# A change to a kernel

A Trainium2 kernel in raw Bass. Each change is traced through the code before it is run; then its result is given, and at the end why.

## The inputs

From the reference program:

~~~python
D_MODEL = 1024
BATCH = 1
SEQ = 256
DEPTH = 2
CTX_LEN = 256
GRID_W = 64
W_FOURIER = D_MODEL // 2
N_FOURIER_GROUPS = 4
W_SSM = D_MODEL // 2
SSM_GROUP = 16
N_SSM_GROUPS = W_SSM // SSM_GROUP
SSM_STATE = 64
DT_MIN = 1e-3
DT_MAX = 1e-1
D_FF = ((8 * D_MODEL // 3 + 255) // 256) * 256
N_EXPERTS = 8
TOP_K = 2
D_FF_EXPERT = 7 * D_MODEL // 2
N_DENSE = (DEPTH + 1) // 2
N_MOE = DEPTH // 2
OFF_SSM = W_FOURIER
OFF_GA = W_FOURIER + W_SSM
OFF_GB = OFF_GA + D_MODEL
IN_COLS = OFF_GB + D_MODEL
EPS = 1e-6
POS_BASE = 10000.0
kernel_name = 'fourier_s5_gated_moe_diffusion_block'
~~~

The reference program's inputs, by name, type and shape:

~~~text
x: float32 [1, 256, 1024]
c: float32 [1, 1024]
ctx: float32 [1, 256, 1024]
c_ctx: float32 [1024]
w_mod: float32 [2, 1024, 6144]
b_mod: float32 [2, 6144]
norm1_g: float32 [2, 1024]
norm2_g: float32 [2, 1024]
w_in: float32 [2, 1024, 3072]
w_four: float32 [2, 512, 1024]
ssm_a_re: float32 [2, 2, 32, 64]
ssm_a_im: float32 [2, 2, 32, 64]
ssm_log_dt: float32 [2, 2, 32]
ssm_b_re: float32 [2, 2, 32, 64, 16]
ssm_b_im: float32 [2, 2, 32, 64, 16]
ssm_c_re: float32 [2, 2, 32, 16, 64]
ssm_c_im: float32 [2, 2, 32, 16, 64]
ssm_d: float32 [2, 512]
w_glu_a: float32 [2, 512, 1024]
w_glu_b: float32 [2, 512, 1024]
w_out: float32 [2, 1024, 1024]
ffn_w_gate: float32 [1, 1024, 2816]
ffn_w_up: float32 [1, 1024, 2816]
ffn_w_down: float32 [1, 2816, 1024]
moe_w_router: float32 [1, 1024, 8]
moe_b_router: float32 [1, 8]
moe_w_gate: float32 [1, 8, 1024, 3584]
moe_w_up: float32 [1, 8, 1024, 3584]
moe_w_down: float32 [1, 8, 3584, 1024]
final_g: float32 [1024]
~~~

## The kernel

This version passes the check below. Parts that the changes do not touch are left out, as marked.

~~~python
from contextlib import ExitStack
import numpy as np
import concourse.bass as bass
from concourse import mybir
F32 = mybir.dt.float32
F32R = mybir.dt.float32r
I32 = mybir.dt.int32
U32 = mybir.dt.uint32
ALU = mybir.AluOpType
ACT = mybir.ActivationFunctionType
AX = mybir.AxisListType
P = 128
D = 1024
KD = D // P
CTX = 256
SEQ = 256
NT = CTX + SEQ
DEPTH = 2
WF = 512
MB = WF // P
CHUNK = 8
NCH = NT // CHUNK
ST = 64
SG = 16
# ... lines 25 to 33 left out
SLOT = 4096
NLAG = 2 * CHUNK - 1
GW = NLAG * SG
ADA_TILES = 12 * DEPTH
MOD_BATCH = (4, 8, 12, ADA_TILES)
FFN_MOD = 12
ITS = 2 * MB
# ... lines 41 to 72 left out
def program(nc, a, out, bps, cks, gds, uds, yds):
    top = ExitStack()
    with top:
        def sem(name):
            return top.enter_context(nc.semaphore(name))
        def sb(stack, name, shape, dt=F32):
            return stack.enter_context(nc.sbuf_tensor(name, shape, dt))
        ps = top.enter_context(nc.psum_tensor("ps", [P, 8, 512], F32))
        con = sb(top, "con", [P, C_N])
        hT = sb(top, "hT", [P, KD, NT])
# ... lines 83 to 100 left out
        raw_in = sem("raw_in")
        params_in = sem("params_in")
        landed = [sem(f"landed{i}") for i in range(RING)]
        dve_step = sem("dve_step")
# ... lines 105 to 112 left out
        powers_made = sem("powers_made")
        bw_stored = sem("bw_stored")
        c_made = sem("c_made")
        b_masked = sem("b_masked")
        cw_stored = [sem(f"cw_stored{i}") for i in range(2)]
        lags_done = sem("lags_done")
        g_made = sem("g_made")
        g_stored = sem("g_stored")
# ... lines 121 to 125 left out
        sq_ready = sem("sq_ready")
# ... lines 127 to 138 left out
        mix_ready = sem("mix_ready")
# ... lines 140 to 150 left out
        def side(keys):
            for n, key in enumerate(keys):
                b = 4 + n % 4
                bank_of[key] = (b, uses[b])
                uses[b] += 1
                if key[0] == "lag":
                    lag_at[key] = ITS * key[1] + 4 * key[2] + 3
                else:
                    side_order.append(key)
        def blocks_of(l, names):
            return [(n, l, m) for n in names for m in range(4 if n in ("u", "f") else 8)]
        dense([("ss", 0, 0)] + blocks_of(0, ("u", "ga", "f", "gb", "ya", "glub", "glua", "out")) + [("ss", 0, 1)], (0, 1))
        side([("turn", 0, n, r) for n in range(ITS) for r in range(2)])
        side([("lag", 0, mh) for mh in range(2)])
        side([("E", 0, m, d) for m in range(4) for d in range(2)])
        side([("dft1", 0, m, t) for m in range(4) for t in range(4)]
             + [("dft2", 0, m, s) for m in range(4) for s in range(2)])
        side([("Y", 0, mh, c) for mh in range(2) for c in range(2)])
        side([("turn", 1, n, r) for n in range(ITS) for r in range(2)])
        side([("lag", 1, mh) for mh in range(2)])
        ffn_keys = []
        for part, size in enumerate(PARTS):
# ... lines 173 to 184 left out
        def place(key):
            b, n = bank_of[key]
            if key in dense_at:
                return ps[:, b, :], dense_done, bank_free[b], dense_at[key], n
            if key in lag_at:
                return ps[:, b, :], lags_done, bank_free[b], lag_at[key], n
            return ps[:, b, :], side_done, bank_free[b], side_at[key], n
        def bank_for(pe, key):
            bank, _, free, _, n = place(key)
# ... lines 194 to 196 left out
        def arrived(eng, key):
            bank, done, free, i, _ = place(key)
            eng.wait_ge(done, i + 1)
            return bank, free
        def taken(eng, key):
            _, _, free, _, n = place(key)
            eng.wait_ge(free, n + 1)
        ffn_tiles = []
        for part, size in enumerate(PARTS):
            first = part * PARTS[0] // 2
            ffn_tiles += [("ffn_gu", 0, n) for n in range(first, first + size // 2)]
# ... lines 208 to 220 stand in the diff
        stream += [("w_glu_b", 1, 0), ("w_glu_a", 1, 0), ("w_out", 1, 0), ("w_out", 1, 1)]
        moves = stream
        stream = [k for k in stream if k[0] not in ("pack", "toep", "ys")]
        stream_at = {k: i for i, k in enumerate(stream)}
# ... lines 225 to 262 left out
        aT = sb(early, "aT", [P, KD, NT])
        ring = [sb(early, f"ring{i}", [P, SLOT]) for i in range(RING)]
        silu_c = sb(early, "silu_c", [P, KD, 2])
        mid = ExitStack()
        mix = ExitStack()
        zt = sb(mix, "zt", [P, CHUNK, 2, 32])
        lam1 = sb(mix, "lam1", [P, 2, 2 * 32])
# ... lines 270 to 275 stand in the diff
        pack = sb(mix, "pack", [P, MB, NT])
        GR = sb(mix, "GR", [P, 2 * SLOT])
        G2 = GR[:, 0:SLOT].rearrange("p (k t) -> p k t", k=KD)
# ... lines 279 to 284 left out
        zint = sb(par, "zint", [P, 2 * 32], I32)
        par.close()
# ... lines 287 to 294 stand in the diff
        CW0 = sb(work, "CW0", [P, 2, 4, (CHUNK + 1) * SG])
        LB0 = sb(work, "LB0", [P, 4, 2, 32])
        Gs = sb(work, "Gs", [P, 2, GW])
        work.close()
        stage = sb(mix, "stage", [P, MB, NT])
# ... lines 300 to 336 left out
        S = sb(moe, "S", [P, 2, P])
# ... lines 338 to 384 left out
        def _(sp):
            sp.dma_start(silu_c[:], a["cT"]).then_inc(cond_in, 16)
            sp.dma_start(con[:, :], a["con"]).then_inc(inputs_in, 16)
            def ring_load(key):
                n = stream_at[key]
                if n == RING:
                    for t, name in ((bmod, "bmod"), (gains, "gains"), (dskip, "dskip"), (wrt, "wrt"), (brt, "brt")):
                        sp.dma_start(t[:], a[name]).then_inc(inputs_in, 16)
# ... lines 393 to 403 stand in the diff
                        sp.wait_ge(mod_rows_done, before[2] + 1)
                    else:
                        _, done, _, at, _ = place(last_use[before])
                        sp.wait_ge(done, at + 1)
                src = tile_src(key)
                sp.dma_start(ring[n % RING][:, 0:src.shape[-1]], src).then_inc(landed[n % RING], 16)
            def pack_load(l):
                sp.wait_ge(u_stored, 16 * 4 * (l + 1))
# ... lines 412 to 415 left out
            def toep_load(l):
                sp.wait_ge(g_stored, 16 * 2 * (l + 1))
                for m in range(4):
                    _, done, _, at, _ = place(("dft2", l, m, 1))
                    sp.wait_ge(done, at + 1)
# ... lines 421 to 424 left out
            def ys_move(l, mh):
# ... lines 426 to 430 left out
                for j in range(CHUNK):
                    sp.dma_start(dv.rearrange("m (g p) (j c) -> j p (m g) c", p=SG, j=CHUNK)[j],
                                 yv[SG * j:SG * j + SG]).then_inc(y_stored[mh], 16)
                sp.wait_ge(y_stored[mh], 16 * CHUNK * (l + 1))
                sp.dma_start(pack[:, 2 * mh:2 * mh + 2, 0:CHUNK * n], dv.rearrange("m p c -> p m c")).then_inc(ys_in, 16)
# ... lines 436 to 448 left out
            def experts(pas):
                with sp.Fori(0, NE) as e:
                    x = e + NE * pas
                    for t in range(MRING, TILES + MRING):
                        sp.wait_ge(low_done, x * (2 * TILES) + 2 * (t - MRING) + 2)
# ... lines 454 to 457 left out
            sp.wait_ge(dense_done, dense_at[("out", DEPTH - 1, 7)] + 1)
# ... lines 459 to 461 left out
            sp.wait_ge(mlanded[MRING - 1], 16 * (NE * TILES // MRING + 1))
            sp.wait_ge(count_ready, 1)
            most = sp.value_load(cnti[0:1, 0:1], min_val=0, max_val=SEQ)
            with sp.If(most > P):
                experts(1)
                sp.wait_ge(mlanded[MRING - 1], 16 * (2 * NE * TILES // MRING + 1))
            sp.wait_ge(out_ready, 1)
            sp.dma_start(out, fin).then_inc(out_stored, 16)
            sp.wait_ge(out_stored, 16)
        @block.scalar
        def _(act):
            steps = [0]
            def link(ins):
                steps[0] += 1
                ins.then_inc(act_step, 1)
                act.wait_ge(act_step, steps[0])
            for t, n in ((zi, "lam"), (ldt, "ldt")):
                act.dma_start(t[:], a[n]).then_inc(table_in, 16)
            act.dma_start(hT[:], a["xT"]).then_inc(params_in, 16)
            act.dma_start(aT[:, :, 0:SEQ], a["pos"]).then_inc(params_in, 16)
            act.dma_start(raw[:].rearrange("p a r c h -> p (a r c h)"), a["bc"][0]).then_inc(raw_in, 16)
            act.wait_ge(cond_in, 16)
            nc.scalar.activation(silu_c[:], silu_c[:], ACT.Silu).then_inc(silu_c_ready, 1)
            def mod_rows(t):
                act.wait_ge(mod_rows_done, t + 1)
                if t >= 2:
# ... lines 488 to 494 stand in the diff
                    act.wait_ge(u_stored, 16 * 4)
# ... lines 496 to 504 stand in the diff
                                         scale=con[:, C_MC + c:C_MC + c + 1]).then_inc(b_masked, 1)
            def turned(l, n):
                mh, q = n // 4, n % 4
                if l == 1 and n:
                    act.wait_ge(bw_stored, 16 * n)
# ... lines 510 to 514 left out
                if l == 1:
                    for r in range(2):
                        taken(act, ("turn", l, n, r))
# ... lines 518 to 524 stand in the diff
                              CWs[b][:].rearrange("p r g c -> p (r g) c")[:, :, o:o + P]).then_inc(cw_stored[b], 16)
            def store_lags(l, mh):
                act.wait_ge(g_made, 2 * l + mh + 1)
                act.dma_start(gds[l, 2 * mh:2 * mh + 2].rearrange("m p c -> p m c"), Gs[:]).then_inc(g_stored, 16)
            def stage_u(l, m):
# ... lines 530 to 536 stand in the diff
                taken(act, key)
                act.dma_start(uds[l, m], stage[:, m, :]).then_inc(u_stored, 16)
            def stage_y(l, mh):
                n = NCH - HALF_C * l
                for c in range(2):
                    bank, free = arrived(act, ("Y", l, mh, c))
                    if mh == 0 and c == 0 and l == 0:
                        act.wait_ge(cw_stored[0], 16 * 4)
                        act.wait_ge(g_stored, 16 * 2)
# ... lines 546 to 561 left out
            def weights_high(i):
                if i >= len(ffn_tiles):
                    return
                if i >= 2:
                    _, done, _, at, _ = place(last_use[ffn_tiles[i - 2]])
                    act.wait_ge(done, at + 1)
                n_ = stream_at[ffn_tiles[i]]
                act.wait_ge(landed[n_ % RING], 16 * (n_ // RING + 1))
                w_ = tile_src(ffn_tiles[i]).shape[-1]
                nc.scalar.activation(FWH[i % 2][:, 0:w_], ring[n_ % RING][:, 0:w_], ACT.Copy).then_inc(w_high, 1)
# ... lines 572 to 574 left out
            def shift(l, n_):
                lo = CTX if (l, n_) == (1, 1) else 0
                split = (l, n_) == (0, 1)
                for kk in range(KD):
                    act.wait_ge(a_block, KD * (2 * l + n_) + kk + 1)
# ... lines 580 to 584 left out
            for l in range(DEPTH):
                t0 = CTX * l
# ... lines 587 to 596 left out
                if l == 0:
                    for k in range(4):
                        evac(("ga", l, k), G[:, k, t0:NT], ACT.Sigmoid, n)
                        turned(0, 2 * k)
                        turned(0, 2 * k + 1)
                        if k == 1:
                            mod_rows(5)
# ... lines 604 to 626 stand in the diff
                for m in range(4):
                    for s in range(l, 2):
                        evac(("dft2", l, m, s), uF[:, m, s * 256:s * 256 + 256], cols=256)
# ... lines 630 to 643 stand in the diff
                        store_reads(1, m)
                        if m in (5, 7):
# ... lines 646 to 653 stand in the diff
                root("ss", l, 1)
                shift(l, 1)
                if l == 0:
                    ahead = 2
                    for part, size in enumerate(PARTS):
                        m0 = part * PARTS[0]
                        for m in range(m0, m0 + size):
# ... lines 661 to 664 left out
                                hidden_high(m - 1, m0)
                            if m % 2:
# ... lines 667 to 679 stand in the diff
            nc.scalar.activation(wt[:, :, 1:2], wt[:, :, 0:1], ACT.Exp).then_inc(weights_exp, 1)
# ... lines 681 to 691 left out
            def take_high(pas, e, what, dst):
                b, _, u = misc_use(pas, e, what)
                act.wait_ge(misc_done, u + 1)
                nc.scalar.activation(dst, ps[:, 6 + b, :], ACT.Copy).then_inc(misc_high, 1)
            def take_weights(pas, e, par):
                b, _, u = misc_use(pas, e, ("W", 0))
                act.wait_ge(misc_done, u + 1)
                nc.scalar.activation(SWT[:, par, :], ps[:, 6 + b, 0:SEQ], ACT.Copy).then_inc(misc_taken[b], 1)
# ... lines 700 to 741 left out
        def _(dve):
            V = nc.vector
            steps = [0]
            def link(ins):
                steps[0] += 1
                ins.then_inc(dve_step, 1)
                dve.wait_ge(dve_step, steps[0])
# ... lines 749 to 758 stand in the diff
            def exp_to(dst, x, n, r, w, ti, cols):
# ... lines 760 to 762 left out
                link(V.tensor_scalar(n[:, c], n[:, c], 1.4426950408889634, BIG, ALU.mult, ALU.add))
# ... lines 764 to 824 left out
            link(V.tensor_tensor(z[3], z[3], z[7], ALU.add))
            link(V.tensor_tensor(wv[:, 0, :], z[3], d1, ALU.mult))
            link(V.tensor_tensor(z[3], li, are, ALU.mult))
# ... lines 828 to 833 stand in the diff
                A_r, A_i = zt[:, k0 - 1:k1, 0, :], zt[:, k0 - 1:k1, 1, :]
# ... lines 835 to 843 left out
            def tables(l):
# ... lines 845 to 848 left out
                V.tensor_copy(L8[:, 0:2, :], zt[:, CHUNK - 1])
# ... lines 850 to 858 stand in the diff
                wr, wi = (wv[:, r, 32 * l:32 * l + 32].unsqueeze(2).to_broadcast([P, 32, SG]) for r in range(2))
                br, bi = raw[:, 0, 0], raw[:, 0, 1]
# ... lines 861 to 865 left out
                V.tensor_tensor(bi, x3, x4, ALU.add).then_inc(bbar_ready, 1)
# ... lines 867 to 885 left out
            def in_powers(l, n):
                d, b, back = n % 2, (n % 2 if l == 0 else 0), 2 - l
                c0 = 8 * (n // 2) + 4 * d
                if n >= back:
                    for r in range(2):
                        _, done, _, at, _ = place(("turn", l, n - back, r))
                        dve.wait_ge(done, at + 1)
                v = BPs[b][:].rearrange("p r g (j h) -> p r g j h", h=SG)
                j0 = 0 if d else CHUNK - 1
                for r in range(2):
                    V.tensor_copy(v[:, r, :, j0, :], raw[:, 0, r, c0:c0 + 4, :])
                js = slice(1, CHUNK) if d else slice(0, CHUNK - 1)
                ks = list(range(1, CHUNK)) if d else list(range(CHUNK - 1, 0, -1))
# ... lines 899 to 905 stand in the diff
                        dve.wait_ge(u_stored, 16 * 4)
# ... lines 907 to 915 stand in the diff
                V.tensor_scalar(v[:, 1, :, q0, :], raw[:, 1, 1, c0:c0 + 4, :], -1.0, None, ALU.mult)
                qs = slice(1, CHUNK + 1) if d else slice(0, CHUNK)
                ks = list(range(1, CHUNK + 1)) if d else list(range(CHUNK, 0, -1))
                spread(l, n, 1, [v[:, r, :, qs, :] for r in range(2)], ks).then_inc(c_made, 1)
                dve.wait_ge(c_made, ITS * l + n + 1)
            def lag_rows(l, mh):
                key = ("lag", l, mh)
                if 2 * l + mh:
                    dve.wait_ge(g_stored, 16 * (2 * l + mh))
                bank, free = arrived(dve, key)
                V.tensor_copy(Gs[:].rearrange("p m c -> p (m c)"), bank[:, 0:2 * GW]).then_inc(free, 1)
                taken(dve, key)
                o = SG * (CHUNK - 1)
                for m in range(2):
                    last = V.scalar_tensor_tensor(Gs[:, m, o:o + SG], con[:, C_E16:C_E16 + SG],
                                                  dskip[:, l, 2 * mh + m:2 * mh + m + 1], Gs[:, m, o:o + SG],
                                                  ALU.mult, ALU.add)
                last.then_inc(g_made, 1)
            def mod_columns(n_):
                lo, hi = (MOD_BATCH[n_ - 1] if n_ else 0), MOD_BATCH[n_]
                dve.wait_ge(mod_cols_done, hi)
                V.tensor_tensor(modf[:, 4 * lo:4 * hi, :],
                                ps[:, 3, 8 * lo:8 * hi].rearrange("p (a c) -> p a c", c=2),
                                bmodf[:, 4 * lo:4 * hi].unsqueeze(2).to_broadcast([P, 4 * (hi - lo), 2]),
                                ALU.add).then_inc(mod_cols_taken, 1)
                dve.wait_ge(mod_cols_taken, n_ + 1)
# ... lines 942 to 946 left out
            def square(m, lo):
                V.tensor_tensor(aT[:, m, lo:NT], hT[:, m, lo:NT], hT[:, m, lo:NT], ALU.mult).then_inc(sq_ready, 1)
            def norm(l, n_):
# ... lines 950 to 958 left out
                if (l, n_) == (0, 1):
                    for kk in range(KD):
                        dve.wait_ge(a_high, kk + 1)
                        for s_ in range(2):
                            v = slice(256 * s_, 256 * s_ + 256)
# ... lines 964 to 969 stand in the diff
                    dve.wait_ge(w_high, i + 1)
                    V.tensor_tensor(ringl[s_][:, 0:w_], ring[s_][:, 0:w_], FWH[i % 2][:, 0:w_].bitcast(F32),
                                    ALU.subtract).then_inc(w_low, 1)
# ... lines 973 to 987 left out
            for l in range(DEPTH):
                t0 = CTX * l
                n_ = NT - t0
# ... lines 991 to 994 left out
                if l == 0:
# ... lines 996 to 1006 stand in the diff
                        bank, free = arrived(dve, ("E", l, m, d))
                        c0 = 8 * m + 4 * d
                        V.tensor_copy(H[:, 1:NCH + 1, :, c0:c0 + 4],
                                      bank.rearrange("p (g r c) -> p c r g", g=4, r=2)).then_inc(free, 1)
                taken(dve, ("E", l, 3, 1))
                l8r = L8[:, 0:1, :].to_broadcast([P, 2, 32])
                l8x = L8[:, 1:3, :]
                UN = 8
                sb0 = scans[0]
                with dve.Fori(0, NCH // UN) as i:
                    for u in range(UN):
# ... lines 1018 to 1024 left out
                        V.tensor_tensor(sc1[:], sc1[:], nxt, ALU.add).then_inc(scan_step, 1)
                        dve.wait_ge(scan_step, sb0 + i * (4 * UN) + 4 * u + 3)
                        V.tensor_tensor(nxt, sc1[:], sc2[:], ALU.add).then_inc(scan_step, 1)
                    dve.wait_ge(scan_step, sb0 + i * (4 * UN) + 4 * UN)
# ... lines 1029 to 1034 stand in the diff
                        in_powers(1, m)
                    taken(dve, ("ga", l, m))
                    bank, free = arrived(dve, ("ya", l, m))
                    V.tensor_tensor(G[:, m, t0:NT], G[:, m, t0:NT], bank[:, 0:n_], ALU.mult).then_inc(free, 1)
                if l == 0:
                    for k in range(ITS):
                        out_powers(1, k)
                        if k in (4, 7):
                            lag_rows(1, k // 5)
                for m in range(8):
                    taken(dve, ("glub", l, m))
                    taken(dve, ("gb", l, m))
# ... lines 1047 to 1058 stand in the diff
                norm(l, 1)
                if l == 0:
                    ahead = 2
# ... lines 1062 to 1095 left out
            V.tensor_tensor(sel[:], oh[:, :, 0, :], oh[:, :, 1, :], ALU.add).then_inc(sel_ready, 1)
# ... lines 1097 to 1126 left out
            def take_low(pas, e, what, x, high, low):
                b, _, u = misc_use(pas, e, what)
# ... lines 1129 to 1133 left out
            def scatter(pas, e, j):
                b, _, u = misc_use(pas, e, ("S", j))
# ... lines 1136 to 1145 left out
            def experts(pas):
# ... lines 1147 to 1183 left out
                b, n, _ = misc_use(pas, "after", ("S", 3))
# ... lines 1185 to 1189 left out
            V.tensor_tensor(fin, hT[:, :, CTX:NT], hT[:, :, CTX:NT], ALU.mult).then_inc(sq_ready, 1)
# ... lines 1191 to 1194 left out
            V.tensor_tensor(fin, fin,
                            gains[:, 4, :].unsqueeze(2).to_broadcast([P, KD, SEQ]), ALU.mult).then_inc(out_ready, 1)
        @block.tensor
        def _(pe):
            mm = nc.tensor.matmul
            def mod_sums(t):
                n = stream_at[("mod", 0, t)]
                pe.wait_ge(landed[n % RING], 16 * (n // RING + 1))
                if t:
                    pe.wait_ge(mod_rows_taken, t)
                wv = ring[n % RING][:].rearrange("p (k c) -> p k c", k=KD)
                for k in range(KD):
                    g = 32 * (k % 4)
                    last = mm(ps[g:g + 2, 2, :], silu_c[:, k, :], wv[:, k, :],
                              start=(k < 4), stop=(k >= 4), skip_group_check=True)
                last.then_inc(mod_rows_done, 1)
            def mod_turn(t):
                pe.wait_ge(mod_rows_taken, t + 1)
                if t in MOD_BATCH:
                    pe.wait_ge(mod_cols_taken, MOD_BATCH.index(t) + 1)
                for q in range(4):
                    last = mm(ps[:, 3, 8 * t + 2 * q:8 * t + 2 * q + 2], mrow[:, t % 2, P * q:P * q + P],
                              con[:, C_SEL:C_SEL + 2], start=True, stop=True)
                last.then_inc(mod_cols_done, 1)
            def turn(l, n):
                b = n % 2 if l == 0 else 0
                pe.wait_ge(powers_made, ITS * l + n + 1)
                for r in range(2):
                    bank = bank_for(pe, ("turn", l, n, r))
                    for g in range(4):
# ... lines 1225 to 1231 stand in the diff
                bank = bank_for(pe, ("lag", l, mh)) if q == 0 else place(("lag", l, mh))[0]
                o = GW * (q // 2) + (SG * (CHUNK - 1) if q % 2 else 0)
                s_ = 0 if q % 2 else SG
                for r in range(2):
                    for g in range(4):
                        rows = slice(32 * g, 32 * g + 32)
                        last = mm(bank[rows, o:o + P], LBs[b][:, g, r, :], CWs[b][:, r, g, s_:s_ + P],
                                  start=(q == 0 and r == 0), stop=(q == 3 and r == 1), skip_group_check=True)
                last.then_inc(lags_done, 1)
# ... lines 1241 to 1251 left out
            def slot(key):
                n = stream_at[key]
                pe.wait_ge(landed[n % RING], 16 * (n // RING + 1))
                return ring[n % RING]
            def product(key, pairs, cols=NT, blocks=None):
                bank = bank_for(pe, key)
                for k, (w, x) in enumerate(pairs):
                    if blocks:
                        pe.wait_ge(blocks[0], blocks[1] + k + 1)
                    last = mm(bank[:, 0:cols], w, x, start=(k == 0), stop=(k == len(pairs) - 1))
                last.then_inc(place(key)[1], 1)
            def split_product(key, wh, wl, xh, xl, n, blocks, tile):
# ... lines 1264 to 1275 left out
                last.then_inc(place(key)[1], 1)
            def sums(l, n):
                lo = CTX if (l, n) == (1, 1) else 0
                bank = bank_for(pe, ("ss", l, n))
                for k in range(KD):
                    pe.wait_ge(sq_ready, KD * (2 * l + n) + k + 1)
                    last = mm(bank[:, lo:NT], ones, aT[:, k, lo:NT], start=(k == 0), stop=(k == KD - 1))
                last.then_inc(dense_done, 1)
            for l in range(DEPTH):
                t0 = CTX * l
                n_ = NT - t0
                sums(l, 0)
                w = slot(("w_in", l, 1))[:].rearrange("p (k c) -> p k c", k=KD)
                for m in range(4):
                    product(("u", l, m), [(w[:, k, P * m:P * m + P], aT[:, k, :]) for k in range(KD)],
# ... lines 1291 to 1315 stand in the diff
                if l == 0:
                    for n in (ITS - 2, ITS - 1):
                        for r in range(2):
                            taken(pe, ("turn", 0, n, r))
                for m in range(4):
# ... lines 1321 to 1323 left out
                    for d in range(2):
                        bank = bank_for(pe, ("E", l, m, d))
                        for g in range(4):
                            for r in range(2):
                                o = (2 * g + r) * NCH
                                for c in range(2):
# ... lines 1330 to 1333 left out
                                        u_ = u_.rearrange("p (s c) -> p s c", s=2)[:, :, ::-1]
                                        o_ = o_.rearrange("p (s c) -> p s c", s=2)
# ... lines 1336 to 1344 stand in the diff
                        product(("dft1", l, m, t), [(uF[:, m, P * t:P * t + P], con[:, C_CS:C_CS + 256])], 256)
                for m in range(4):
                    for s in range(l, 2):
                        pairs = []
                        for k in range(2):
                            t = 2 * s + k
                            taken(pe, ("dft1", l, m, t))
                            pairs += [(Q[:, t, m, 0:P], con[:, C_CN + 256 * k:C_CN + 256 * k + 256]),
# ... lines 1353 to 1365 stand in the diff
                    if mh == 0:
                        pe.wait_ge(toep_in, 16 * CHUNK * (l + 1))
# ... lines 1368 to 1394 left out
                for m in range(8):
                    product(("ya", l, m), [(w[:, k, P * m:P * m + P], uF[:, k, t0:NT]) for k in range(MB)], n_)
# ... lines 1397 to 1425 stand in the diff
                if l == 0:
                    for i_, (name, _, t) in enumerate(ffn_tiles):
                        pe.wait_ge(w_high, i_ + 1)
# ... lines 1429 to 1438 left out
                        else:
                            if t == 0:
                                pe.wait_ge(hid_low, sum(PARTS[:part + 1]))
                            wh, wl = (v.rearrange("p (k c) -> p k c", k=PARTS[part])
                                      for v in (FWH[i_ % 2][:, 0:w_], low))
                            for m in range(2):
# ... lines 1445 to 1454 stand in the diff
                              start=(k == 0), stop=(k == KD - 1))
            last.then_inc(logits_done, 1)
# ... lines 1457 to 1471 left out
            def misc(pas, e, what):
                b, n, _ = misc_use(pas, e, what)
# ... lines 1474 to 1502 left out
            def experts(pas):
# ... lines 1504 to 1508 left out
                for g in range(2):
                    b, n, _ = misc_use(pas, "before", ("G", g))
                    pe.wait_ge(misc_taken[b], n + 1)
                with pe.Fori(0, NE // 2) as i:
                    for par in range(2):
                        e = i * 2 + par
                        x = e + NE * pas
                        for t, (kind, c) in enumerate(moe_order):
                            buf = (par + t) % 2
                            high = x * (2 * TILES) + 2 * t
                            if kind == "down":
# ... lines 1520 to 1522 left out
                                b, n, _ = misc_use(pas, e, ("T", c))
                                pe.wait_ge(misc_taken[b], n + 1)
                            else:
# ... lines 1526 to 1529 left out
                                if kind == "gate" and c == 0 and par:
                                    for g in range(2):
                                        b, n, _ = misc_use(pas, e - 1, ("G", g))
# ... lines 1533 to 1569 left out
                    for g in range(2):
                        b, n, _ = misc_use(pas, e, ("G", g))
# ... lines 1572 to 1579 left out
            pe.wait_ge(sq_ready, 2 * DEPTH * KD + 1)
# ... lines 1581 to 1647 left out
~~~

## The check

Each version is built for the chip and then run in the instruction-level simulator with its race detector on. The run must end, and the outputs must be finite and agree with the reference within bounds. A version can fail by a data race, a semaphore race, a deadlock, NaN or inf, wrong values, a read of memory that it has not written, or a refusal by the build. The simulator fills memory that was never written with NaN and refuses most reads of bytes that still belong to an earlier tile.

## Change 1, to the kernel above

~~~diff
--- before.py
+++ after.py
@@ -208,13 +208,13 @@
             ffn_tiles += [("ffn_down" + str(part), 0, n) for n in range(4)]
         def mods(*ts):
             return [("mod", 0, t) for t in ts]
-        stream = mods(0, 1, 2, 3) + [("w_in", 0, 1)] + mods(4) + [("w_in", 0, 2), ("pack", 0, 0)] + mods(5)
-        stream += [("w_in", 0, 3)] + mods(6) + [("w_in", 0, 0)] + mods(7) + [("w_in", 0, 4), ("w_in", 0, 5)]
-        stream += [("toep", 0, 0), ("ck", 0, 0), ("ck", 0, 1), ("w_four", 0, 0)] + mods(8)
-        stream += [("ys", 0, 0), ("ys", 0, 1), ("w_glu_b", 0, 0)] + mods(9) + [("w_glu_a", 0, 0)] + mods(10)
-        stream += [("w_out", 0, 0)] + mods(11) + [("w_out", 0, 1)]
+        stream = mods(0, 1, 2, 3) + [("w_in", 0, 1)] + mods(4) + [("w_in", 0, 2)] + mods(5) + [("w_in", 0, 3), ("pack", 0, 0)]
+        stream += mods(6) + [("w_in", 0, 0)] + mods(7) + [("w_in", 0, 4)] + mods(8) + [("w_in", 0, 5)] + mods(9)
+        stream += [("ck", 0, 0), ("toep", 0, 0), ("ck", 0, 1), ("w_four", 0, 0)] + mods(10)
+        stream += [("ys", 0, 0), ("ys", 0, 1), ("w_glu_b", 0, 0)] + mods(11) + [("w_glu_a", 0, 0)]
+        stream += [("w_out", 0, 0), ("w_out", 0, 1)]
         for i, key in enumerate(ffn_tiles):
-            stream += [key] + (mods(FFN_MOD + i) if FFN_MOD + i < ADA_TILES else [])
+            stream += [key] + (mods(FFN_MOD + i - 1) if 0 < i <= ADA_TILES - FFN_MOD else [])
         stream += [("w_in", 1, 1), ("w_in", 1, 0), ("bp", 1, 0), ("pack", 1, 0), ("bp", 1, 1)]
         stream += [("w_in", 1, n) for n in (2, 3, 4, 5)]
         stream += [("toep", 1, 0), ("ck", 1, 0), ("ck", 1, 1), ("w_four", 1, 0), ("ys", 1, 0), ("ys", 1, 1)]
@@ -270,6 +270,10 @@
         wv = sb(mix, "wv", [P, 2, 2 * 32])
         raw = sb(mix, "raw", [P, 2, 2, 32, SG])
         tmp = sb(mix, "tmp", [P, 32 * SG])
+        work1 = ExitStack()
+        CW1 = sb(work1, "CW1", [P, 2, 4, (CHUNK + 1) * SG])
+        LB1 = sb(work1, "LB1", [P, 4, 2, 32])
+        work1.close()
         BP0 = sb(mix, "BP0", [P, 2, 4, P])
         BWs = sb(mix, "BWs", [P, 4, 2, P])
         G = sb(mix, "G", [P, KD, NT])
@@ -287,8 +291,6 @@
         uF = sb(mix, "uF", [P, MB, NT])
         prep = ExitStack()
         BP1 = sb(prep, "BP1", [P, 2, 4, P])
-        CW1 = sb(prep, "CW1", [P, 2, 4, (CHUNK + 1) * SG])
-        LB1 = sb(prep, "LB1", [P, 4, 2, 32])
         prep.close()
         H = sb(mix, "H", [P, NCH + 1, 2, 32])
         work = ExitStack()
@@ -393,11 +395,8 @@
                 if key[0] == "bp":
                     sp.wait_ge(bw_stored, 16 * 4 * (key[2] + 1))
                 if key[0] == "ck":
-                    if key[1] == 0:
-                        for b in range(2):
-                            sp.wait_ge(cw_stored[b], 16 * 2 * (key[2] + 1))
-                    else:
-                        sp.wait_ge(cw_stored[0], 16 * (4 + 4 * (key[2] + 1)))
+                    for b in range(2):
+                        sp.wait_ge(cw_stored[b], 16 * (4 * key[1] + 2 * (key[2] + 1)))
                 if n >= RING:
                     before = stream[n - RING]
                     if before[0] == "mod":
@@ -488,7 +487,7 @@
                     act.wait_ge(mod_cols_done, t - 1)
                 nc.scalar.activation(mrow[:, t % 2, :], ps[:, 2, :], ACT.Copy).then_inc(mod_rows_taken, 1)
             def masked(l, n):
-                b = n % 2 if l == 0 else 0
+                b = n % 2
                 c0 = 8 * (n // 2) + 4 * (n % 2)
                 act.wait_ge(bbar_ready, l + 1)
                 if l == 0 and n == 0:
@@ -496,9 +495,10 @@
                 if l == 1 and n == 0:
                     for mh in range(2):
                         act.wait_ge(y_stored[mh], 16 * CHUNK)
-                back = 2 - l
-                if n >= back:
-                    act.wait_ge(lags_done, ITS * l + n - back + 1)
+                if l == 1 and n == 1:
+                    act.wait_ge(bw_stored, 16 * ITS)
+                if n >= 2:
+                    act.wait_ge(lags_done, ITS * l + n - 1)
                 for c in range(2):
                     nc.scalar.activation(LBs[b][:].rearrange("p g r (c h) -> p c r g h", c=2)[:, c],
                                          raw[:, 0, :, c0:c0 + 4, :], ACT.Copy,
@@ -518,7 +518,7 @@
                     act.dma_start(bps[mh][:, D * q:D * q + D], BWs[:].rearrange("p g r c -> p (g r c)"))\
                         .then_inc(bw_stored, 16)
             def store_reads(l, n):
-                b = n % 2 if l == 0 else 0
+                b = n % 2
                 o = 0 if n % 2 == 0 else SG
                 act.wait_ge(c_made, ITS * l + n + 1)
                 act.dma_start(cks[2 * l + n // 4][:, D * (n % 4):D * (n % 4) + D].rearrange("p (a c) -> p a c", a=8),
@@ -530,7 +530,7 @@
                 key = ("u", l, m)
                 bank, free = arrived(act, key)
                 if l == 1 and m == 0:
-                    act.wait_ge(cw_stored[0], 16 * (4 + ITS))
+                    act.wait_ge(cw_stored[0], 16 * ITS)
                     act.wait_ge(g_stored, 16 * 4)
                 nc.scalar.activation(stage[:, m, :].rearrange("p (j c) -> p j c", j=CHUNK),
                                      bank.rearrange("p (c j) -> p j c", j=CHUNK), ACT.Copy).then_inc(free, 1)
@@ -604,23 +604,13 @@
                     masked(0, 0)
                     masked(0, 1)
                     for k in range(4, 8):
-                        i = 2 * (k - 4)
                         evac(("ga", l, k), G[:, k, t0:NT], ACT.Sigmoid, n)
-                        store_reads(0, i)
-                        store_reads(0, i + 1)
-                        if k == 7:
-                            store_lags(0, 0)
-                        if i + 2 < ITS:
-                            masked(0, i + 2)
-                            masked(0, i + 3)
-                    mod_rows(6)
-                    act.wait_ge(b_masked, 2 * ITS)
-                    act.dma_start(raw[:].rearrange("p a r c h -> p (a r c h)"), a["bc"][1]).then_inc(raw_in, 16)
+                        if k == 5:
+                            mod_rows(6)
                 for m in range(4):
                     evac(("f", l, m), uF[:, m, t0:NT], cols=n)
-                if l == 0:
-                    store_lags(0, 1)
-                    mod_rows(7)
+                    if l == 0 and m == 1:
+                        mod_rows(7)
                 for m in range(4):
                     for t in range(2 * l, 4):
                         evac(("dft1", l, m, t), Q[:, t, m, :], cols=2 * P)
@@ -630,14 +620,30 @@
                 if l == 1:
                     for m in range(8):
                         evac(("ga", l, m), G[:, m, t0:NT], ACT.Sigmoid, n)
+                if l == 0:
+                    mod_rows(8)
                 for m in range(8):
                     evac(("gb", l, m), G2[:, m, t0:NT], ACT.Sigmoid, n)
+                    if l == 0 and m < 4:
+                        for i in range(2 * m, 2 * m + 2):
+                            store_reads(0, i)
+                        if m == 3:
+                            store_lags(0, 0)
+                        for i in range(2 * m + 2, 2 * m + 4):
+                            if i < ITS:
+                                masked(0, i)
+                    if l == 0 and m == 4:
+                        store_lags(0, 1)
+                        act.wait_ge(b_masked, 2 * ITS)
+                        act.dma_start(raw[:].rearrange("p a r c h -> p (a r c h)"), a["bc"][1]).then_inc(raw_in, 16)
+                    if l == 0 and m == 5:
+                        mod_rows(9)
                 stage_y(l, 0)
                 stage_y(l, 1)
                 if l == 0:
                     for m in range(8):
                         turned(1, m)
-                    mod_rows(8)
+                    mod_rows(10)
                 for m in range(8):
                     if l == 0:
                         masked(1, m)
@@ -646,8 +652,6 @@
                             store_lags(1, m // 6)
                     evac(("glub", l, m), aT[:, m, t0:NT], ACT.Sigmoid, n)
                 if l == 0:
-                    mod_rows(9)
-                    mod_rows(10)
                     mod_rows(11)
                     weights_high(0)
                     weights_high(1)
@@ -667,13 +671,13 @@
                                 if m == m0 + size - 1:
                                     hidden_high(m, m0)
                                 weights_high(ahead)
-                                if FFN_MOD + ahead - 2 < ADA_TILES:
-                                    mod_rows(FFN_MOD + ahead - 2)
+                                if 3 <= ahead < ADA_TILES - FFN_MOD + 3:
+                                    mod_rows(FFN_MOD + ahead - 3)
                                 ahead += 1
                         for t in range(4):
                             weights_high(ahead)
-                            if FFN_MOD + ahead - 2 < ADA_TILES:
-                                mod_rows(FFN_MOD + ahead - 2)
+                            if 3 <= ahead < ADA_TILES - FFN_MOD + 3:
+                                mod_rows(FFN_MOD + ahead - 3)
                             ahead += 1
             act.sem_inc(ye_ready, 2)
             act.wait_ge(top_ready, 1)
@@ -749,10 +753,6 @@
             link(V.memset(epst[:], EPS))
             link(V.memset(ps[:, 2, :], 0.0))
             dve.sem_inc(mod_bank_zero, 1)
-            dve.wait_ge(params_in, 2 * 16)
-            link(V.tensor_tensor(hT[:, :, CTX:NT], hT[:, :, CTX:NT], aT[:, :, 0:SEQ], ALU.add))
-            for m in range(KD):
-                V.tensor_tensor(aT[:, m, :], hT[:, m, :], hT[:, m, :], ALU.mult).then_inc(sq_ready, 1)
             dve.wait_ge(table_in, 2 * 16)
             z = [zs[:, k, :] for k in range(14)]
             BIG = 12582912.0
@@ -828,6 +828,10 @@
             link(V.tensor_tensor(z[7], l1, aim, ALU.mult))
             link(V.tensor_tensor(z[3], z[3], z[7], ALU.subtract))
             link(V.tensor_tensor(wv[:, 1, :], z[3], d1, ALU.mult))
+            dve.wait_ge(params_in, 2 * 16)
+            link(V.tensor_tensor(hT[:, :, CTX:NT], hT[:, :, CTX:NT], aT[:, :, 0:SEQ], ALU.add))
+            for m in range(KD):
+                V.tensor_tensor(aT[:, m, :], hT[:, m, :], hT[:, m, :], ALU.mult).then_inc(sq_ready, 1)
             dve.wait_ge(inputs_in, 6 * 16)
             def power(k0, k1, by):
                 cnt_ = k1 - k0 + 1
@@ -850,9 +854,7 @@
                 V.tensor_scalar(L8[:, 2, :], zt[:, CHUNK - 1, 1, :], -1.0, None, ALU.mult)
                 dve.wait_ge(raw_in, 16 * (l + 1))
                 if l:
-                    for r in range(2):
-                        _, done, _, at, _ = place(("turn", 0, ITS - 2, r))
-                        dve.wait_ge(done, at + 1)
+                    dve.wait_ge(cw_stored[1], 16 * 4)
                 flat = BP0[:].rearrange("p r g c -> p (r g c)")
                 x1, x2, x3, x4 = (v.rearrange("p (c h) -> p c h", h=SG)
                                   for v in (tmp[:], rms[:], flat[:, 0:512], flat[:, 512:1024]))
@@ -899,7 +901,7 @@
                 spread(l, n, 0, [v[:, r, :, js, :] for r in range(2)], ks).then_inc(powers_made, 1)
                 dve.wait_ge(powers_made, ITS * l + n + 1)
             def out_powers(l, n):
-                d, b, back = n % 2, (n % 2 if l == 0 else 0), 2 - l
+                d, b = n % 2, n % 2
                 c0 = 8 * (n // 2) + 4 * d
                 if n == 0:
                     if l == 0:
@@ -907,9 +909,15 @@
                     else:
                         for mh in range(2):
                             dve.wait_ge(y_stored[mh], 16 * CHUNK)
-                if n >= back:
-                    dve.wait_ge(lags_done, ITS * l + n - back + 1)
-                    dve.wait_ge(cw_stored[b], 16 * (n // 2 if l == 0 else 4 + n))
+                if n == 1:
+                    for r in range(2):
+                        _, done, _, at, _ = place(("turn", l, ITS - 1, r))
+                        dve.wait_ge(done, at + 1)
+                    if l == 1:
+                        dve.wait_ge(bw_stored, 16 * ITS)
+                if n >= 2:
+                    dve.wait_ge(lags_done, ITS * l + n - 1)
+                    dve.wait_ge(cw_stored[b], 16 * (4 * l + n // 2))
                 v = CWs[b][:].rearrange("p r g (k h) -> p r g k h", h=SG)
                 q0 = 0 if d else CHUNK
                 V.tensor_copy(v[:, 0, :, q0, :], raw[:, 1, 0, c0:c0 + 4, :])
@@ -964,6 +972,7 @@
                             last = V.scalar_tensor_tensor(aTl[:, kk, v], aT[:, kk, v], modv[:, 0, 24 + kk, s_:s_ + 1],
                                                           aTh[:, kk, v].bitcast(F32), ALU.add, ALU.subtract)
                         last.then_inc(a_ready, 1)
+                    weights_low(1)
             def weights_low(i):
                 if i < len(ffn_tiles):
                     s_, w_ = stream_at[ffn_tiles[i]] % RING, tile_src(ffn_tiles[i]).shape[-1]
@@ -996,11 +1005,6 @@
                     tables(0)
                     for k in range(ITS):
                         in_powers(0, k)
-                    for k in range(ITS):
-                        out_powers(0, k)
-                        if k == 5:
-                            lag_rows(0, 0)
-                    lag_rows(0, 1)
                 link(V.memset(H[:, 0], 0.0))
                 for m in range(4):
                     for d in range(2):
@@ -1029,6 +1033,11 @@
                 scans[0] = sb0 + 4 * NCH
                 if l == 0:
                     mod_columns(1)
+                    for k in range(ITS):
+                        out_powers(0, k)
+                        if k == 5:
+                            lag_rows(0, 0)
+                    lag_rows(0, 1)
                     tables(1)
                 for m in range(8):
                     if l == 0:
@@ -1047,12 +1056,17 @@
                     bank, free = arrived(dve, ("glua", l, m))
                     V.tensor_tensor(aT[:, m, t0:NT], aT[:, m, t0:NT], bank[:, 0:n_], ALU.mult).then_inc(free, 1)
                     taken(dve, ("glua", l, m))
-                    link(V.tensor_tensor(G2[:, m, t0:NT], G2[:, m, t0:NT], aT[:, m, t0:NT], ALU.mult))
+                    g2 = G2[:, m, t0:NT].rearrange("p (c j) -> p c j", j=CHUNK)
+                    link(V.tensor_tensor(g2, g2, aT[:, m, t0:NT].rearrange("p (j c) -> p c j", j=CHUNK)[:, :, ::-1], ALU.mult))
                     V.tensor_tensor(G[:, m, t0:NT], G[:, m, t0:NT], G2[:, m, t0:NT], ALU.add).then_inc(mix_ready, 1)
+                if l == 0:
+                    for b in range(2):
+                        dve.wait_ge(cw_stored[b], 16 * ITS)
+                    dve.wait_ge(g_stored, 16 * 4)
                 for m in range(8):
                     residual(("out", l, m), l, m, 16, t0)
-                    if l == 0 and m in (3, 6):
-                        weights_low(m // 5)
+                    if l == 0 and m == 3:
+                        weights_low(0)
                 if l == 0:
                     mod_columns(2)
                     norm_gain(0, 1)
@@ -1225,7 +1239,7 @@
                         last = nc.tensor.transpose(bank[:, P * g:P * g + P], BPs[b][:, r, g, :], ident)
                     last.then_inc(side_done, 1)
             def lags(l, n):
-                b = n % 2 if l == 0 else 0
+                b = n % 2
                 mh, q = n // 4, n % 4
                 pe.wait_ge(c_made, ITS * l + n + 1)
                 pe.wait_ge(b_masked, 2 * (ITS * l + n + 1))
@@ -1291,25 +1305,25 @@
                             blocks=(a_ready, KD * 2 * l) if m == 0 else None)
                     if l == 0 and m == 1:
                         mod_sums(4)
+                def gate_a(k):
+                    w = slot(("w_in", l, 2 + k // 4))[:].rearrange("p (k c) -> p k c", k=KD)
+                    product(("ga", l, k), [(w[:, q, P * (k % 4):P * (k % 4) + P], aT[:, q, t0:NT]) for q in range(KD)], n_)
                 if l == 0:
                     mod_turn(4)
-                    for k in range(8):
-                        w = slot(("w_in", l, 2 + k // 4))[:].rearrange("p (k c) -> p k c", k=KD)
-                        product(("ga", l, k), [(w[:, q, P * (k % 4):P * (k % 4) + P], aT[:, q, :]) for q in range(KD)])
-                        for i in range(2):
-                            if k < 4:
-                                turn(0, 2 * k + i)
-                            else:
-                                lags(0, 2 * (k - 4) + i)
+                    for k in range(4):
+                        gate_a(k)
+                        turn(0, 2 * k)
+                        turn(0, 2 * k + 1)
                         if k == 1:
                             mod_sums(5)
                         if k == 2:
                             mod_turn(5)
-                    mod_sums(6)
                 def fourier_in():
                     wf = slot(("w_in", l, 0))[:].rearrange("p (k c) -> p k c", k=KD)
                     for m in range(4):
                         product(("f", l, m), [(wf[:, k, P * m:P * m + P], aT[:, k, t0:NT]) for k in range(KD)], n_)
+                        if l == 0 and m == 1:
+                            mod_sums(7)
                 if l == 1:
                     fourier_in()
                 pe.wait_ge(pack_in, 16 * CHUNK * (l + 1))
@@ -1336,9 +1350,13 @@
                                     last = mm(o_, w[:, d, g, r, rows], u_, start=True, stop=True)
                         last.then_inc(side_done, 1)
                 if l == 0:
+                    for k in range(4, 8):
+                        gate_a(k)
+                        if k == 5:
+                            mod_sums(6)
                     mod_turn(6)
                     fourier_in()
-                    mod_sums(7)
+                    mod_turn(7)
                 for m in range(4):
                     taken(pe, ("f", l, m))
                     for t in range(2 * l, 4):
@@ -1353,13 +1371,22 @@
                                       (Q[:, t, m, P:2 * P], con[:, C_SN + 256 * k:C_SN + 256 * k + 256])]
                         product(("dft2", l, m, s), pairs, 256)
                 if l == 0:
-                    mod_turn(7)
+                    mod_sums(8)
                 for name, tile in ((("gb", 4),) if l == 0 else (("ga", 2), ("gb", 4))):
                     for h in range(2):
                         w = slot(("w_in", l, tile + h))[:].rearrange("p (k c) -> p k c", k=KD)
                         for m in range(4):
                             product((name, l, 4 * h + m),
                                     [(w[:, k, P * m:P * m + P], aT[:, k, t0:NT]) for k in range(KD)], n_)
+                            if l == 0 and h == 0:
+                                if m == 0:
+                                    mod_turn(8)
+                                lags(0, 2 * m)
+                                lags(0, 2 * m + 1)
+                            if l == 0 and (h, m) == (1, 1):
+                                mod_sums(9)
+                        if l == 0 and h == 1:
+                            mod_turn(9)
                 n = NCH - HALF_C * l
                 for mh in range(2):
                     w = slot(("ck", l, mh))[:].rearrange("p (m d r g c) -> p m d r g c", m=2, d=2, r=2, g=4)
@@ -1397,29 +1424,26 @@
                     if l == 0:
                         turn(1, m)
                 if l == 0:
-                    mod_sums(8)
-                    mod_turn(8)
-                ys_in_order = [pack[:, k, 0:CHUNK * n].rearrange("p (j c) -> p c j", j=CHUNK)[:, :, ::-1] for k in range(MB)]
+                    mod_sums(10)
                 for name in ("glub", "glua"):
                     w = slot(("w_" + name[:3] + "_" + name[3], l, 0))[:].rearrange("p (k c) -> p k c", k=MB)
                     pe.wait_ge(ys_in, 16 * 2 * (l + 1))
                     for m in range(8):
-                        product((name, l, m), [(w[:, k, P * m:P * m + P], ys_in_order[k]) for k in range(MB)], n_)
+                        product((name, l, m), [(w[:, k, P * m:P * m + P], pack[:, k, 0:CHUNK * n]) for k in range(MB)], n_)
                         if l == 0 and name == "glub":
                             lags(1, m)
-                    if l == 0:
-                        mod_sums(9 if name == "glub" else 10)
-                        mod_turn(9 if name == "glub" else 10)
+                        if l == 0 and name == "glub" and m == 0:
+                            mod_turn(10)
+                    if l == 0 and name == "glub":
+                        mod_sums(11)
+                if l == 0:
+                    mod_turn(11)
                 pe.wait_ge(mix_ready, 8 * l + 8)
                 for h in range(2):
                     w = slot(("w_out", l, h))[:].rearrange("p (k c) -> p k c", k=KD)
                     for m in range(4):
                         product(("out", l, 4 * h + m),
                                 [(w[:, k, P * m:P * m + P], G[:, k, t0:NT]) for k in range(KD)], n_)
-                    if l == 0 and h == 0:
-                        mod_sums(11)
-                if l == 0:
-                    mod_turn(11)
                 sums(l, 1)
                 if l == 1:
                     pe.wait_ge(a_ready, 4 * KD)
@@ -1445,10 +1469,10 @@
                                 split_product((name[4:], l, 2 * t + m), wh[:, :, P * m:P * m + P],
                                               wl[:, :, P * m:P * m + P], hidh, hidl, PARTS[part],
                                               None, i_ + 1)
-                        if i_ and FFN_MOD + i_ <= ADA_TILES:
-                            mod_turn(FFN_MOD + i_ - 1)
-                        if FFN_MOD + i_ < ADA_TILES:
-                            mod_sums(FFN_MOD + i_)
+                        if 1 < i_ <= ADA_TILES - FFN_MOD + 1:
+                            mod_turn(FFN_MOD + i_ - 2)
+                        if 0 < i_ <= ADA_TILES - FFN_MOD:
+                            mod_sums(FFN_MOD + i_ - 1)
             for t in range(2):
                 for k in range(KD):
                     last = mm(ps[:, 7, NE * t:NE * t + NE], aT[:, k, CTX + P * t:CTX + P * t + P], wrt[:, k, :],
~~~

### Trace

1. The diff, hunk by hunk.
   - `stream`: reordered. `ck 0 0` now precedes `toep`, and the FFN mods move one tile later.
   - `CW1`/`LB1`: moved out of `prep` into a closed `work1` before `BP0`.
   - `ring_load`: the ck waits use both `cw_stored`.
   - `masked`, `store_reads`, `out_powers`, `lags`: two buffers (`n % 2`) in both layers, with new waits on `lags_done`, `bw_stored` and turn.
   - `stage_u`: waits for `16 * ITS`.
   - ACT schedule: `store_reads(0, ..)`, `masked(0, 2..)` and `store_lags(0, ..)` move into the gb loop, and the `mod_rows` calls move.
   - DVE: the pos add and squares move after the `wv` arithmetic. `tables` waits for `cw_stored[1]`. `weights_low(1)` moves into `norm`. `out_powers(0, k)` and `lag_rows(0, ..)` move from before the E loop to after the scan. The G2 product is permuted, and waits precede `residual`.
   - PE: `lags(0, ..)` moves from ga 4..7 to gb 0..3. ga 4..7 move after E. glub/glua read `pack` without the permutation. The mods move.
   - No hunk touches the `dense(...)` and `side(...)` calls that number the PSUM bank uses.

2. Mod counts. ADA_TILES is 24 and FFN_MOD is 12. The stream gives i = 1..12 the mods 12..23. PE `mod_sums(FFN_MOD + i_ - 1)` runs 12..23 for i_ = 1..12, and `mod_turn(FFN_MOD + i_ - 2)` runs 12..23 for i_ = 2..13. ACT `mod_rows(FFN_MOD + ahead - 3)` runs 12..23 for ahead = 3..14. The three ranges agree.

3. Do the earlier mods still come once each and in order? PE sums 4, 5, 6, 7, 8, 9, 10, 11, each followed by its turn. ACT rows are 5, 6, 7, 8, 9, 10, 11. `mod_rows(4)` is not in the printed part. The order is consistent.

4. Overlay of CW1/LB1. CW1 is 2·4·144·4 = 4608 B and LB1 is 1024 B. After `work1.close()`, BP0 (4096 B) and BWs (4096 B) take that space. So CW1 covers all of BP0 and 512 B of BWs, and LB1 lies in BWs.
   - In layer 0, `out_powers(0, 1)` waits for `("turn", 0, ITS - 1, r)`, the last PE reads of the BPs.
   - In layer 1, `tables(1)` rewrites BP0 after `cw_stored[1] >= 64`, which is the four odd stores, and after `lag_rows(0, 1)`, which has seen lag steps 0..7 done.
   - `turned(1, 0)` needs `in_powers(1, 0)`, which follows `tables(1)`.
   - `out_powers(1, 1)` and `masked(1, 1)` wait for `bw_stored` 128, all eight stores.
   The overlay closes on these lines.

5. Store counts. Each `cw_stored[b]` gets four stores per layer. `out_powers(1, 3)` waits for `16 * (4 + 1)` on b = 1: four old stores plus store 1. `ck 1 0` waits for 16·6 on both. `stage_u(1)` waits for 128 on `cw_stored[0]`, 8 stores in all. All are reachable.

6. Reload of `raw`. ACT issues it after `store_lags(0, 1)` (which needs `g_made >= 2`, after DVE's last `out_powers(0, 7)`) and after `b_masked >= 16`. No reader of layer 0's raw is left.

7. The permutation. Formerly the glub columns were read as c outer, j reversed. Now they stay (j c), and DVE reads `aT` as `"p (j c) -> p c j"` with `[:, :, ::-1]` against G2 split as (c j). Column c·8+j takes stored (7−j)·n+c, the same mapping as before. `aT` is written by the glub evacuation and multiplied by glua in the same stored order, so values agree.

8. PSUM bank numbering. `side` does, for each key in list order, `b = 4 + n % 4`, `bank_of[key] = (b, uses[b])`, `uses[b] += 1`. The calls for layer 0, unchanged, are turn (16 keys), then lag (2 keys), then E (8), then dft1/dft2, then Y.
   - Turn: four uses in each of banks 4..7, numbers 0..3.
   - `("lag", 0, 0)`: bank 4, number 4. `("lag", 0, 1)`: bank 5, number 4.
   - `("E", 0, 0, 0)`: bank 4, number 5. `("E", 0, 0, 1)`: bank 5, number 5.
   - `("E", 0, 1, 0)`: bank 6, number 4.
   The count in `free` is one per evacuation: `taken` waits for `n + 1`, so use number n may begin only once `free` is n.

9. Does the new PE order keep to this numbering? In the old program PE ran turns at k < 4, lags at k = 4..7, then E, exactly the list. Now PE runs ga 0..3 with the eight turns, then the pack wait, then the E loop. ga 4..7, f, dft1/dft2 follow, and only then gb with `lags(0, 2 * m)`. The lag banks are therefore used after E and dft, while their numbers still precede E.

10. The first E trip. `bank = bank_for(pe, ("E", l, m, d))` with m = 0, d = 0 places bank 4 with n = 5. `bank_for` unpacks `free` and `n` from `place(key)`; its last lines are left out, but those two names have no use there except the wait for the n previous evacuations. Increments to `bank_free[4]` at that point come from the four turn evacuations only, so the semaphore is 4. The fifth, by numbering, is `lag_rows(0, 0)`'s `V.tensor_copy(Gs..., bank[:, 0:2 * GW]).then_inc(free, 1)`.

11. Can that increment arrive from another engine first? DVE reaches `lag_rows(0, 0)` only after the E loop (`arrived(dve, ("E", l, m, d))`), `taken(dve, ("E", l, 3, 1))` and the scan. It also needs `lags_done >= 4`, which PE gives in gb, after E in its own program order. PE waits for DVE, and DVE waits for `side_done` of E from PE. ACT does not free bank 4 either: `masked(0, 0)` and `masked(0, 1)` touch only LB, then it evacuates ga 4.., which PE has not issued. The cycle is closed on every schedule.

12. Would it be harmless if the hidden wait were weaker? The numbering would still disagree with the actual uses in banks 4 and 5. `taken` for E and dft1 keys there would count one evacuation too many. The printed waits alone do not show a second certain stop, since for example `taken(pe, ("dft1", 0, 3, 0))` wants 11 and 12 can come.

13. `weights_low(1)` in `norm`: ACT runs `weights_high(0)` and `(1)` before its root, so `w_high` 2 is reachable. The layout of `ringl` is not printed.

14. Weighing. Buffers, counts and permutation hold where they are printed. The lag bank uses of layer 0 move behind E and dft while the `side` list keeps them ahead. The forecast is that PE stops at the first E bank waiting for a fifth release of bank 4, DVE stops at E's arrival, and the run deadlocks. The only reservation is the unseen tail of `bank_for`.

Verdict before the run: it deadlocks (chance of passing: 6 in 100).

### Result

The version failed with a data race.

~~~text
RaceCondition: Single-core race (core 0)
READ(BP1) without proper synchronization with prior op WRITE(H) which is DVE instruction #211, but this READ is only synchronized with DVE instructions through #210.
Prior Instruction I-2683 : DVE Memset wait:S[powers_made]>=8 out=[dt.float32@H_set:[[4160, 128], [1, 64]]] mode=Const constant=0  update:S[dve_step]++1
Current Instruction I-5688 :  PE Matmult wait:S[bank_free6]>=3 out=[dt.float32@ps_set+3072:[[4096, 128], [1, 128]]] in=[dt.float32@con_set:[[1940, 128], [1, 128]], dt.float32@BP1_set:[[1024, 128], [1, 128]]] start_tensor_calc=True stop_tensor_calc=True is_transpose=True tile_size=(128, 128) tile_position=(0, 0) 
~~~

## Trying a fix

The message sets DVE #211, the memset of H[:, 0], whose own wait is powers_made >= 8, against a PE transpose reading BP1 under bank_free6 >= 3. Key ("turn", 0, 7, 0) has index 14: bank 6, use 3, buffer BP1. `prep` is closed before H, so H starts on BP1's bytes. PE knows DVE only through #210, the last powers. Formerly out_powers and lag_rows stood before the memset and waited for lags, which PE issues after its turns; moving them behind the scan removed that order. DVE must wait for turn 7 before the memset; layer 1 never uses BP1. A second lost order is the one of steps 8 to 11: bank_free6 >= 3 shows use n waiting for n releases, so the lag list must follow dft2 and precede Y.

~~~diff
--- before.py
+++ after.py
@@ -162,8 +162,8 @@
         dense([("ss", 0, 0)] + blocks_of(0, ("u", "ga", "f", "gb", "ya", "glub", "glua", "out")) + [("ss", 0, 1)], (0, 1))
         side([("turn", 0, n, r) for n in range(ITS) for r in range(2)])
-        side([("lag", 0, mh) for mh in range(2)])
         side([("E", 0, m, d) for m in range(4) for d in range(2)])
         side([("dft1", 0, m, t) for m in range(4) for t in range(4)]
              + [("dft2", 0, m, s) for m in range(4) for s in range(2)])
+        side([("lag", 0, mh) for mh in range(2)])
         side([("Y", 0, mh, c) for mh in range(2) for c in range(2)])
         side([("turn", 1, n, r) for n in range(ITS) for r in range(2)])
@@ -1006,4 +1006,8 @@
                     for k in range(ITS):
                         in_powers(0, k)
+                if l == 0:
+                    for r in range(2):
+                        _, done, _, at, _ = place(("turn", 0, ITS - 1, r))
+                        dve.wait_ge(done, at + 1)
                 link(V.memset(H[:, 0], 0.0))
                 for m in range(4):
~~~

The new wait is side_done >= 16. PE reaches it with powers_made 8 and ACT's turn evacuations, so no cycle arises. Banks 4 and 5 then count four turns, two E, six dft, lag as use 12 and Y as use 13, while banks 6 and 7 give Y use 12, matching PE's order. lag_at is unaffected. The remaining risk is an overlay or ring wait in left-out lines, such as the FFN buffers, that relied on the old order. Chance of passing: 77 in 100.

The patched version failed with a data race.

~~~text
RaceCondition: Single-core race (core 0)
WRITE(FWH0) without proper synchronization with prior op READ(GR) which is DVE instruction #733, but this WRITE is only synchronized with DVE instructions through #731.
Prior Instruction I-3310 : DVE TensorTensor wait:S[dve_step]>=149 out=[dt.float32@G_set+2560:[[4096, 128], [1, 512]]] in=[dt.float32@G_set+2560:[[4096, 128], [1, 512]], dt.float32@GR_set+2560:[[8192, 128], [1, 512]]] op=AluOpType.add  update:S[mix_ready]++1
Current Instruction I-1028 : ACT Activation wait:S[landed1]>=144 out=[dt.float32r@FWH0_set:[[4096, 128], [1, 4096]]] in=[dt.float32@ring1_set:[[4096, 128], [1, 4096]], 0, 1, 0] func=ActivationFunctionType.Copy  update:S[w_high]++1
~~~

### A second try, on top of the first

The first faults are gone: the run reports neither BP1 against H nor a deadlock, and another fault now shows. DVE #733 adds GR (G2) into G at element 2560 = 5 · 512, so m = 5; dve_step >= 149 is its own wait. ACT writes FWH0, which reuses GR's bytes, after landed1 >= 144 and knows DVE only through #731. Formerly mod_rows(11) held weights_high(0) back, because PE issued mod_sums(11) after its mix_ready wait and four out products. The change issues mod_sums(11) after glub, so only glub evacuations stand between. ACT needs mix_ready >= 8 itself, after mod_rows(11), which PE's mod_turn(11) needs. CW1 now lies on BP0 and BWs; whether FWH1 reaches there is not printed, but likely enough to await the odd stores, cw_stored[1] >= 128, too.

~~~diff
--- before.py
+++ after.py
@@ -654,4 +654,6 @@
                 if l == 0:
                     mod_rows(11)
+                    act.wait_ge(mix_ready, 8)
+                    act.wait_ge(cw_stored[1], 16 * ITS)
                     weights_high(0)
                     weights_high(1)
~~~

mix_ready 8 follows every layer-0 read and write of G2, and needs only glua from PE, whose banks DVE frees; ACT has finished glub and mod_rows(11) by then, so no cycle forms. All eight odd stores are issued earlier, so 128 is reachable. The remaining risk is another left-out overlay, such as ringl or the FFN buffers against G or the last Gs and CW0 stores, or a shifted mod tile in the FFN. Chance of passing: 73 in 100.

The patched version passed the check.

The run confirms the patch as a whole; no chip ran it, and no hunk was tested alone. `mix_ready` cures the `GR` race and keeps the new schedule. The `cw_stored[1]` wait rests on a guess at FWH1's place and is more order than shown to be needed. In the second try, "so only glub evacuations stand between" is false: ring1's load also waits for `("glua", 0, 7)`, and that product for the release of glua 5's bank.

## Why change 1 failed

The rule comes from the code and the messages: a compute write over reused bytes must be ordered after the last access to them by another engine or a DMA, here by its own wait or by a chain of waits. `H` follows the closed `prep`. Before the change, DVE's `lags_done` waits gave that cover. Without them, DVE's last wait on PE before the memset is for turn (0, 5), because `back` is 2. A wait for turn 7's second half covers all turns, since the Trainium skill says matmuls complete in program order.

The same rule decides the second race. Ring1's load covers glua 5's product into `aT`, but not the two DVE instructions behind it that read G2.

For the banks the rule is that the `side` list must follow PE's order of use within each bank, since each use waits for the count of its predecessors.

A chip can be harmed too: engines run independently, and the transpose can read zeros in half of its 128 columns.

The trace in hindsight. Step 4 followed CW1 and LB1 out of `prep` but left the tenant that stayed, BP1, and did not ask what `H` overlays, so step 14's claim that the printed buffers hold is false. Step 11 lists DVE's new order yet passes over `link(V.memset(H[:, 0], 0.0))`. The printed allocations, `back = 2 - l` and the moved calls showed the race, which is met before any E bank.

The deadlock of steps 8 to 11 follows from the code but no run showed it: the race came first, and the first try moved the lag list together with its cure.

Step 3 checked the order of the mods but not what the moved `mod_sums(11)` had held back. That was a real further fault, as the second run showed. The reordered `stream` took away a second cover: the tile three places before the first FFN tile, whose last use ring1's load awaits, was `("w_out", 0, 0)`, used behind PE's `mix_ready` wait, and became `("w_glu_a", 0, 0)`, used before it. That FWH0 overlays `GR` is not printed in the kernel; the lost tie to `mix_ready` is.

To carry over. When a change moves a block with waits away from in front of a write, list every buffer that shares the written bytes through a closed stack, and find a remaining wait, or chain of waits, that covers its last reader and last writer. Do this for the tenants that stayed as well as for those that moved, and for waits lost through another engine's moved call.
